# A change to a kernel

A Trainium2 kernel in Tile. Each change is traced through the code before it is run; then its result is given, and at the end why.

## The inputs

From the reference program:

~~~python
D_MODEL = 1024
BATCH = 1
SEQ = 1024
DEPTH = 2
NORM_EPS = 1e-6
GDN_HEADS = 4
GDN_HEAD_DIM = 128
GDN_WIDTH = GDN_HEADS * GDN_HEAD_DIM
GDN_CHUNK = 64
CONV_WIDTH = 4
GDN_COLS = 4 * GDN_WIDTH + 2 * GDN_HEADS
RWKV_HEADS = 8
RWKV_HEAD_DIM = 64
RWKV_WIDTH = RWKV_HEADS * RWKV_HEAD_DIM
DECAY_LORA = 64
AAA_LORA = 64
GATE_LORA = 128
RWKV_COLS = 3 * RWKV_WIDTH + DECAY_LORA + AAA_LORA + GATE_LORA
RWKV_GN_EPS = 64e-5
MIX_WIDTH = GDN_WIDTH + RWKV_WIDTH
LRU_WIDTH = D_MODEL
LRU_BLOCKS = 4
LRU_BLOCK = LRU_WIDTH // LRU_BLOCKS
LRU_C = 8.0
D_FF = -(-8 * D_MODEL // (3 * 256)) * 256
kernel_name = 'hybrid_gdn_rwkv7_rglru_block'
~~~

The reference program's inputs, by name, type and shape:

~~~text
x: float32 [1, 1024, 1024]
c: float32 [1, 1024]
norm_pre: float32 [2, 2, 1024]
norm_post: float32 [2, 2, 1024]
ada_w: float32 [2, 2, 1024, 3072]
ada_b: float32 [2, 2, 3072]
ffn_w_gate: float32 [2, 1024, 2816]
ffn_w_up: float32 [2, 1024, 2816]
ffn_w_down: float32 [2, 2816, 1024]
mix_w_in: float32 [1, 1024, 3848]
mix_w_out: float32 [1, 1024, 1024]
gdn_conv_w: float32 [1, 4, 1536]
gdn_a_log: float32 [1, 4]
gdn_dt_bias: float32 [1, 4]
gdn_norm_w: float32 [1, 128]
rwkv_mu: float32 [1, 1792]
rwkv_w0: float32 [1, 512]
rwkv_w2: float32 [1, 64, 512]
rwkv_a0: float32 [1, 512]
rwkv_a2: float32 [1, 64, 512]
rwkv_g2: float32 [1, 128, 512]
rwkv_k_k: float32 [1, 512]
rwkv_k_a: float32 [1, 512]
rwkv_r_k: float32 [1, 8, 64]
rwkv_ln_w: float32 [1, 512]
rwkv_ln_b: float32 [1, 512]
lru_w_in: float32 [1, 1024, 2048]
lru_conv_w: float32 [1, 4, 1024]
lru_conv_b: float32 [1, 1024]
lru_wa: float32 [1, 4, 256, 256]
lru_ba: float32 [1, 1024]
lru_wx: float32 [1, 4, 256, 256]
lru_bx: float32 [1, 1024]
lru_lambda: float32 [1, 1024]
lru_w_out: float32 [1, 1024, 1024]
~~~

## The kernel

This version passes the check below. Parts that the changes do not touch are left out, as marked.

~~~python
import math
from contextlib import ExitStack
from itertools import chain
import numpy as np
import concourse.bass as bass
import concourse.tile as tile
from concourse import mybir
from concourse._compat import with_exitstack
F32 = mybir.dt.float32
F32R = mybir.dt.float32r
F16 = mybir.dt.float16
BF16 = mybir.dt.bfloat16
AF = mybir.ActivationFunctionType
ALU = mybir.AluOpType
PSUM = bass.MemoryType.PSUM
DRAM = bass.MemoryType.DRAM
T, D, DFF = 1024, 1024, 2816
TH = 512
KD = D // 128
NF = DFF // 128
NORM_EPS = 1e-6
GN_EPS = 64e-5
EXPM05 = math.exp(-0.5)
MIX0 = 14
COUNTS = ((33, 24, 13), (25, 28, 25))
PARTS = ((0, 1), (1, 1), (2, 1))
PRE = 0
F_BANKS = ("mm", "mm", "es", "sb", "sa", "sa", "sa", "sb")
M_BANKS = ("mm", "mm", "es", "sa", "mm", "mm", "es", "sa")
G_TAGS = ("p",) * 6 + ("s1",) * 4 + ("cy",) * 6 + ("ar",) * 2 + ("s2",) * 2 + ("e",) * 2
NC32 = 832
G_LEVELS = 7
R_LEVELS = 6
NC16 = 128 + 64 + G_LEVELS * 128 + R_LEVELS * 64 + 512
def make_constants():
    p = np.arange(128)[:, None]
    f = np.arange(128)[None, :]
    f64 = np.arange(64)[None, :]
    q = p % 64
    ident = (p == f)
    ones = np.ones((128, 128))
    blk = (p // 64 == f // 64)
    incl = (p <= f)
    below = (p > f)
    bk = np.concatenate([q < f64, q <= f64], 1)
    i64 = (q == f64)
    reset = np.broadcast_to(np.arange(512)[None, :] % 64 != 0, (128, 512))
    parts = [ident, ones, blk, incl, below, bk, i64]
    lev = [ident, i64]
    for n in range(G_LEVELS):
        s = 1 << n
        lev.append((p // (2 * s) == f // (2 * s)) & ((p // s) % 2 == 1) & ((f // s) % 2 == 0))
    for n in range(R_LEVELS):
        s = 1 << n
        lev.append((q // (2 * s) == f64 // (2 * s)) & ((f64 // s) % 2 == 1) & ((q // s) % 2 == 0))
    return np.concatenate([np.asarray(a, np.float32) for a in parts + lev + [reset]], 1)
class Block:
    def __init__(self, ctx, tc, a, out, dbg=None):
        self.ctx, self.tc, self.nc, self.a, self.out = ctx, tc, tc.nc, a, out
        self.dbg = dbg or {}
        self.n = 0
        self.run()
    def nm(self, s):
        self.n += 1
        return f"{s}_{self.n}"
    def pool(self, name, space=None):
        if space is None:
            return self.ctx.enter_context(self.tc.tile_pool(name=name, bufs=1))
        return self.ctx.enter_context(self.tc.tile_pool(name=name, bufs=1, space=space))
    def t(self, tag, shape, dt=F32, bufs=None):
        return self.pools[tag][0].tile(list(shape), dt, name=self.nm(tag), tag=tag, bufs=bufs or self.pools[tag][1])
    def tags(self, pool, **bufs):
        for k, b in bufs.items():
            self.pools[k] = (pool, b)
    def mm(self, out, lhsT, rhs, start=True, stop=True):
        self.nc.tensor.matmul(out, lhsT=lhsT, rhs=rhs, start=start, stop=stop)
    def tr(self, out, in_, n=128):
        self.nc.tensor.transpose(out, in_, self.ident[:n, :n])
    def act(self, out, in_, func, bias=0.0, scale=1.0, accum_out=None):
        if accum_out is not None:
            return self.nc.scalar.activation(out, in_, func, bias=bias, scale=scale, accum_out=accum_out)
        return self.nc.scalar.activation(out, in_, func, bias=bias, scale=scale)
    def split(self, full, tag, eng=None):
        hi, lo = self.pair(tag)
        self.nc.vector.tensor_copy(hi, full)
        (eng or self.nc.vector).tensor_tensor(lo, full, hi, ALU.subtract)
        return hi, lo
    def rsqrt(self, ps, scale, eps_col, tag="e"):
        n = ps.shape[-1]
        s = self.t(tag, [128, n])
        self.act(s, ps, AF.Identity, bias=eps_col, scale=scale)
        y = self.t(tag, [128, n])
        self.act(y, s, AF.Abs_reciprocal_sqrt)
        q = self.t(tag, [128, n])
        self.act(q, y, AF.Square)
        self.nc.vector.scalar_tensor_tensor(s, s, -0.5, q, ALU.mult, ALU.mult)
        self.nc.vector.scalar_tensor_tensor(q, s, 1.5, y, ALU.add, ALU.mult)
        return q
    def load_w(self, w, c0, nk=KD, n=128, tag=None):
        nc = self.nc
        step = 512 // n
        out = []
        for k0 in range(0, nk, step):
            m = min(step, nk - k0)
            wf = self.t("wf", [128, step, n])[:, :m]
            nc.sync.dma_start(wf, w[k0 * 128:(k0 + m) * 128, c0:c0 + n].rearrange("(k p) c -> p k c", p=128))
            wh = self.t(tag or "wh", [128, step, n], F32R)[:, :m]
            wl = self.t(tag or "wl", [128, step, n], F32R)[:, :m]
            nc.scalar.copy(wh, wf)
            (nc.gpsimd if self.pool_lo else nc.vector).tensor_tensor(wl, wf, wh, ALU.subtract)
            out += [(wh[:, k], wl[:, k]) for k in range(m)]
        return out
    def now(self, steps):
        while True:
            try:
                next(steps)
            except StopIteration as e:
                return e.value
    def part(self, kind, steps):
        while True:
            try:
                next(steps)
            except StopIteration as e:
                return e.value
            yield kind
    def gemm_fm(self, ps, w, xs):
        self.now(self.gemm_steps(ps, w, xs))
    def gemm_steps(self, ps, w, xs):
        nk = len(xs)
        for k in range(nk):
            (wh, wl), (xh, xl) = w[k], xs[k]
            self.mm(ps, wh, xh, start=(k == 0), stop=False)
            self.mm(ps, wh, xl, start=False, stop=False)
            self.mm(ps, wl, xh, start=False, stop=(k == nk - 1))
            yield
    def run(self):
        nc, a = self.nc, self.a
        self.pools = {}
        self.bg = iter(())
        self.pool_lo = False
        self.c = self.pool("const")
        main = self.pool("main")
        self.tags(main, wf=2, wh=3, wl=3, ht=16, yx=9, sm1=6, ss=8, e=8, jk=1)
        psum = self.pool("psum", PSUM)
        self.tags(psum, mm=2, es=1, sa=3, sb=2)
        x1, x2, x3, mT = [self.dram(n) for n in ("x1", "x2", "x3", "mT")]
        with ExitStack() as self.ctx:
            self.tags(self.pool("start"), a0=6, k0=12, k1=1)
            self.setup_columns()
            xs = self.normed(a["x"][0], 0, True)
            hs, AB = self.first_h(xs)
            self.setup_constants()
            self.mixer_params(a["mix_w_in"][0])
        with ExitStack() as self.ctx:
            self.tags(self.pool("work"), p=12, ar=2, s1=8, h16=6, cy=12, s2=4, ch=6, sg=2, gp=4, st=2, gb=2, ad=3, egc=3,
                      **{f"S{i}": 1 for i in range(8)})
            hs, AB, late = self.mixer(a["x"][0], x1, mT, hs, AB)
            self.layers(hs, AB, x1, x2, x3, late)
    def pair(self, tag):
        if tag == "ar":
            u = self.t(tag, [128, 2, 512], F32R)
            return u[:, 0], u[:, 1]
        return self.t(tag, [128, 512], F32R), self.t(tag, [128, 512], F32R)
    def tick(self, n=1):
        for _ in range(n):
            next(self.bg, None)
    def drain(self):
        for _ in self.bg:
            pass
    def dram(self, name):
        return self.ctx.enter_context(self.tc.tile_pool(name="d" + name, bufs=1, space=DRAM)).tile([T, D], F32, name=name)
    def setup_constants(self):
        nc, a, c = self.nc, self.a, self.c
        k16 = c.tile([128, NC16], F16, name="k16")
        for j in range(0, NC16, 512):
            n = min(512, NC16 - j)
            st = self.t("k0", [128, 512])
            nc.sync.dma_start(st[:, :n], a["consts"][:, NC32 + j:NC32 + j + n])
            nc.vector.tensor_copy(k16[:, j:j + n], st[:, :n])
        self.id16 = k16[:, 0:128]
        self.i64h = k16[:, 128:192]
        self.glev = [k16[:, 192 + 128 * n:320 + 128 * n] for n in range(G_LEVELS)]
        o = 192 + 128 * G_LEVELS
        self.reset = k16[:, NC16 - 512:]
        self.rlev = [k16[:, o + 64 * n:o + 64 * n + 64] for n in range(R_LEVELS)]
    def setup_columns(self):
# ... lines 187 to 190 left out
        k32 = c.tile([128, 448], F32, name="k32")
        nc.sync.dma_start(k32[:, 0:128], a["consts"][:, 0:128])
        nc.sync.dma_start(k32[:, 128:448], a["consts"][:, 512:NC32])
        kr = c.tile([128, 384], F32R, name="kr")
# ... lines 195 to 202 left out
        sc = c.tile([128, 8], F32, name="sc")
        self.act(sc, pcc[:, 0:8], AF.Silu)
        self.sc = sc
        s1 = self.t("k0", [128, 128])
        nc.scalar.dma_start(s1[0:32], rows(a["norm_pre"], "l s (k p) -> (l s k) p", p=128))
        nc.scalar.dma_start(s1[32:128], rows(a["ada_b"], "l s (k p) -> (l s k) p", p=128))
        s2 = self.t("k0", [128, 128])
        spec = [("rwkv_mu", "o (k p) -> (o k) p", 14), ("rwkv_w0", "o (k p) -> (o k) p", 4),
                ("rwkv_a0", "o (k p) -> (o k) p", 4), ("rwkv_k_k", "o (k p) -> (o k) p", 4),
# ... lines 212 to 216 left out
        for name, pat, n in spec:
            src = a[name].rearrange("o (k h) d -> (o k) (h d)", h=2) if pat is None else rows(a[name], pat, p=128)
            nc.scalar.dma_start(s2[r:r + n], src)
            off[name] = r
            r += n
# ... lines 222 to 228 left out
        pc = self.t("mm", [128, 512])
        self.tr(pc[:, 0:128], s1)
        self.tr(pc[:, 128:128 + r], s2[:r], r)
        self.tr(pc[:, 256:256 + r3], s3[:r3], r3)
        cols = c.tile([128, 384], F32, name="cols")
# ... lines 234 to 240 left out
        dv = c.tile([128, 64], F32, name="dv")
# ... lines 242 to 256 left out
    def softplus_rest(self, y, n):
        nc, ts = self.nc, self.nc.vector.tensor_scalar
        d = self.t("sm1", [128, n])
        ts(d, y, 2.0, 0.0, ALU.add, ALU.add)
        nc.vector.reciprocal(d, d)
        z = self.t("sm1", [128, n])
        nc.vector.tensor_tensor(z, y, d, ALU.mult)
        z2 = self.t("sm1", [128, n])
        nc.vector.tensor_tensor(z2, z, z, ALU.mult)
        ts(d, z2, 2.0 / 17, 2.0 / 15, ALU.mult, ALU.add)
# ... lines 267 to 271 left out
    def softplus(self, x, n):
        nc = self.nc
        y = self.t("sm1", [128, n])
        self.act(y, x, AF.Abs)
        self.act(y, y, AF.Exp, scale=-1.0)
        l = self.softplus_rest(y, n)
        nc.vector.scalar_tensor_tensor(l, x, 0.0, l, ALU.max, ALU.add)
        return l
    def first_h(self, xs):
        nc = self.nc
        ab = self.c.tile([128, 32], F32, name="ab00")
        A, B = ab[:, 16:24], ab[:, 0:8]
        sums = {}
        def columns(cb):
# ... lines 286 to 288 left out
            for k0 in range(0, KD, 4):
                st = self.t("a0", [128, 4, 512])
                nc.sync.dma_start(st, self.a["ada_w"][0, 0][k0 * 128:(k0 + 4) * 128, cb * 512:(cb + 1) * 512].rearrange("(k p) c -> p k c", p=128))
                for k in range(k0, k0 + 4):
                    if k in (1, 3, 5):
                        self.mm(pr[0:1], self.sc[:, k:k + 1], st[:, k - k0], start=(k == 1), stop=(k == 5))
                    else:
                        self.ada_add(acc, st[:, k - k0], k)
            self.act(row[0:1], pr[0:1], AF.Copy)
            sums[cb] = acc, row
        def rest(cb):
            acc, row = sums.pop(cb)
            self.ada_sum(ab, acc, cb, 0, 0, row)
        part = lambda n: self.to_h(xs, A, B, range(4 * n, 4 * n + 4), ("mm", "sb"), True)
        for cb in (2, 0, 3):
            columns(cb)
# ... lines 305 to 310 left out
        return hs + part(1), (A, B)
    def ada_add(self, acc, st, k):
        nc = self.nc
        if k == 0:
            nc.vector.tensor_scalar(acc, st, self.sc[:, 0:1], 0.0, ALU.mult, ALU.add)
        else:
            nc.vector.scalar_tensor_tensor(acc, st, self.sc[:, k:k + 1], acc, ALU.mult, ALU.add)
    def ada_sum(self, ab, acc, cb, l, s, row=None):
        nc = self.nc
        nb = self.adab(l, s)
        ps = self.t("es", [128, 512])
        for m in range(4):
            self.mm(ps[:, m:m + 1], acc[:, m * 128:(m + 1) * 128], self.ones[:, 0:1], stop=row is None)
            if row is not None:
                self.mm(ps[:, m:m + 1], row[0:1, m * 128:(m + 1) * 128], self.ones[0:1, 0:1], start=False)
        nc.vector.tensor_tensor(ab[:, cb * 4:cb * 4 + 4], ps[:, 0:4], nb[:, cb * 4:cb * 4 + 4], ALU.add)
        if cb in (2, 3):
            o = 4 * cb - 8
            nc.vector.scalar_tensor_tensor(ab[:, 16 + o:20 + o], ab[:, 8 + o:12 + o], 1.0, self.pre(l, s)[:, o:o + 4], ALU.add, ALU.mult)
    def ada_steps(self, l, s, tag, blocks, res, gtag):
        nc, a = self.nc, self.a
        w = a["ada_w"][l, s]
        if 0 in blocks:
            ab = self.c.tile([128, 32], F32, name=f"ab{l}{s}")
        res["G"] = []
        for cb in blocks:
            acc = self.t(tag, [128, 512])
            for k in range(KD):
                st = self.t(tag, [128, 512])
                nc.sync.dma_start(st, w[k * 128:(k + 1) * 128, cb * 512:(cb + 1) * 512])
                self.ada_add(acc, st, k)
                yield
            if cb < 4:
                self.ada_sum(ab, acc, cb, l, s)
                if cb == 3:
                    res["A"], res["B"] = ab[:, 16:24], ab[:, 0:8]
            else:
                ps = self.t("es", [128, 512])
                o = (cb - 4) * 512
                br = self.t(tag, [128, 512])
                nc.sync.dma_start(br[0:1], a["ada_b"][l, s:s + 1, 2048 + o:2560 + o])
                nc.vector.tensor_tensor(acc[0:1], acc[0:1], br[0:1], ALU.add)
                self.mm(ps, self.ones, acc)
                wp = self.t(tag, [128, 512])
                nc.sync.dma_start(wp, a["norm_post"][l, s, o:o + 512].partition_broadcast(128))
                g = self.t(gtag, [128, 512])
                nc.vector.tensor_tensor(g, ps, wp, ALU.mult)
                res["G"].append(g)
            yield
    def load_x(self, x, t, tag="yx"):
        out = []
        for j in range(2):
            u = self.t(tag, [128, 512])
            self.nc.sync.dma_start(u, x[t * 128:(t + 1) * 128, j * 512:(j + 1) * 512])
            out.append(u)
        return out
    def rstd(self, ss):
        nc = self.nc
        r = self.t("sm1", [128, 1])
        nc.vector.tensor_tensor(r, ss[:, 0:1], ss[:, 1:2], ALU.add)
        nc.vector.tensor_scalar(r, r, 1.0 / D, NORM_EPS, ALU.mult, ALU.add)
        nc.gpsimd.tensor_tensor(r, r, self.mhalf[:, 0:1], ALU.pow)
        return r
    def square_sum(self, x, col):
        self.act(self.t("jk", [128, 512], BF16), x, AF.Square, accum_out=col)
    def normed(self, x, h, by_act=False):
        nc = self.nc
        xs = []
        for t in range(4):
            u = self.load_x(x, 4 * h + t)
            ss = self.t("sm1", [128, 2])
            for j in range(2):
                self.square_sum(u[j], ss[:, j:j + 1])
            r = self.rstd(ss)
            for j in range(2):
                if by_act:
                    self.act(u[j], u[j], AF.Copy, scale=r)
                else:
                    nc.vector.tensor_scalar(u[j], u[j], r, 0.0, ALU.mult, ALU.add)
            xs.append(u)
        return xs
    def to_h(self, xs, A, B, ks=range(KD), banks=("mm",), spread=False):
        nc = self.nc
        hs = []
        for k in ks:
            ps = self.t(banks[k % len(banks)], [128, 512])
            for t in range(4):
                self.tr(ps[:, t * 128:(t + 1) * 128], xs[t][k // 4][:, (k % 4) * 128:(k % 4) * 128 + 128])
            full = self.t("e", [128, 512])
            self.act(full, ps, AF.Identity, bias=B[:, k:k + 1], scale=A[:, k:k + 1])
            hs.append(self.split(full, "ht", nc.gpsimd if spread and k % 2 else None))
        return hs
    def prenorm(self, x, h, A, B):
        return self.to_h(self.normed(x, h), A, B)
    def down(self, lhs, w, h, x_in, x_out, Gb, banks, xtag="yx", last=False):
        nc = self.nc
        nk = w.shape[0] // 128
        ss = [self.t("ss", [128, 2]) for _ in range(4)]
        ys = [[None, None] for _ in range(4)]
        xs = None
        def prod(ps, g, w, t, k):
            (gh, gl), (wh, wl) = g, w
            sl = slice(t * 128, (t + 1) * 128)
            self.mm(ps, gh[:, sl], wh, start=(k == 0), stop=False)
            self.mm(ps, gh[:, sl], wl, start=False, stop=False)
            self.mm(ps, gl[:, sl], wh, start=False, stop=(k == nk - 1))
        def scaled(t, half):
            self.square_sum(ps[t], ss[t][:, half:half + 1])
            y = self.t("yx", [128, 512])
            nc.vector.tensor_tensor(y, ps[t], Gb[half], ALU.mult)
            ys[t][half] = y
        def finish(t):
            r = self.rstd(ss[t])
            xt = xs[t] if xs else self.load_x(x_in, 4 * h + t)
            for j in range(2):
                nc.vector.scalar_tensor_tensor(xt[j], ys[t][j], r, xt[j], ALU.mult, ALU.add)
                nc.sync.dma_start(x_out[(4 * h + t) * 128:(4 * h + t + 1) * 128, j * 512:(j + 1) * 512], xt[j])
        for half in range(2):
            ps = [self.t(banks[4 * half + t], [128, 512]) for t in range(4)]
            tail = []
            for k in range(nk):
                g = lhs(k)
                self.tick()
                in_tail = last and half == 1 and k >= nk - 7
                wp, = self.load_w(w[k * 128:(k + 1) * 128], half * 512, 1, 512, "ht" if in_tail else None)
                if in_tail:
                    tail.append((k, g, wp))
                else:
                    for t in range(4):
                        prod(ps[t], g, wp, t, k)
                if half == 1 and xtag != "yx" and k == min(nk - 1, 8):
                    xs = [self.load_x(x_in, 4 * h + t, xtag) for t in range(4)]
            for t in range(4):
                for k, g, wp in tail:
                    prod(ps[t], g, wp, t, k)
                scaled(t, half)
                if tail:
                    finish(t)
        if not last:
            for t in range(4):
                finish(t)
    def ffn(self, l, h, hs):
        nc, a = self.nc, self.a
        gs = []
        for f in range(NF):
            pg = self.t("mm", [128, 512])
            self.gemm_fm(pg, self.load_w(a["ffn_w_gate"][l], 128 * f), hs)
            pu = self.t("sa", [128, 512])
            self.gemm_fm(pu, self.load_w(a["ffn_w_up"][l], 128 * f), hs)
            g = self.t("e", [128, 512])
            self.act(g, pg, AF.Silu)
            nc.vector.tensor_tensor(g, pu, g, ALU.mult)
            gs.append(self.split(g, G_TAGS[f]))
            self.tick()
        return gs, a["ffn_w_down"][l]
    def lru(self, h, hs):
        nc, a = self.nc, self.a
        tt, stt, ts = nc.vector.tensor_tensor, nc.vector.scalar_tensor_tensor, nc.vector.tensor_scalar
        w = a["lru_w_in"][0]
        col = self.col
        E = lambda: self.t("e", [128, 512])
        if h == 0:
            n = self.t("sm1", [128, 8])
            ts(n, col["lru_lambda"], -1.0, 0.0, ALU.mult, ALU.add)
            sp = self.softplus(n, 8)
            self.cp = self.c.tile([128, 32], F32, name="cp")
# ... lines 477 to 480 left out
            self.carry = self.c.tile([128, 8], F32, name="carry")
        def branch(b):
            out = []
            for m in (2 * b, 2 * b + 1):
                ps = self.now(self.proj(w, 1024 + 128 * m, hs))
                cv = self.with_tail(ps, m, h)
                y = self.conv(ps, cv, lambda j: col["lru_conv_w"][:, 8 * j + m:8 * j + m + 1], col["lru_conv_b"][:, m:m + 1], "cy")
                out.append((y, self.split(y, "s1")))
            return out
        ys = []
        nxt = branch(0)
        for b in range(4):
# ... lines 493 to 497 left out
            for i, m in enumerate(ms):
                for out, wn, o2 in ((rs, "lru_wa", 16), (gs, "lru_wx", 24)):
                    ps = self.t("sa", [128, 512])
                    self.gemm_fm(ps, self.load_w(a[wn][0, b], 128 * i, 2), xp)
                    o = E()
                    self.act(o, ps, AF.Tanh, scale=0.5, bias=self.cp[:, o2 + m:o2 + m + 1])
                    out.append(o)
            zs = []
            for i, m in enumerate(ms):
                z = self.t("cy", [128, 512])
                ps = self.now(self.proj(w, 128 * m, hs))
                self.act(z, ps, AF.Square, scale=0.044715 ** 0.5)
                stt(z, z, 1.0, ps, ALU.add, ALU.mult)
                self.act(z, z, AF.Tanh, scale=(2 / math.pi) ** 0.5)
                stt(z, z, 1.0, ps, ALU.add, ALU.mult)
                zs.append(z)
            for i, m in enumerate(ms):
                stt(xb[i], gs[i], 1.0, xb[i], ALU.add, ALU.mult)
                self.act(gs[i], rs[i], AF.Exp, scale=self.cp[:, m:m + 1], bias=self.cp[:, m:m + 1])
                self.act(rs[i], rs[i], AF.Tanh, scale=self.cp[:, 8 + m:9 + m], bias=self.cp[:, 8 + m:9 + m])
            for r, g in zip(rs, gs):
                stt(r, g, 1.0, r, ALU.add, ALU.mult)
                stt(g, r, 2.0, r, ALU.add, ALU.mult)
                self.act(g, g, AF.Sqrt, scale=-1.0)
            for i, m in enumerate(ms):
                r, g = rs[i], gs[i]
                stt(xb[i], xb[i], 0.5, g, ALU.mult, ALU.mult)
                ts(r, r, 1.0, 0.0, ALU.add, ALU.add)
                nc.vector.tensor_tensor_scan(g, r, xb[i], 0.0 if h == 0 else self.carry[:, m:m + 1], ALU.mult, ALU.add)
                if h == 0:
                    nc.vector.tensor_copy(self.carry[:, m:m + 1], g[:, 511:512])
                stt(g, g, 0.5, zs[i], ALU.mult, ALU.mult)
                ys.append(self.split(g, "p" if m < 6 else "ar"))
        return ys, a["lru_w_out"][0]
    def layers(self, hs, AB, x1, x2, x3, late):
        out = self.out[0]
        subs = [(lambda h, hs: self.ffn(0, h, hs), x1, x2), (self.lru, x2, x3), (lambda h, hs: self.ffn(1, h, hs), x3, out)]
        ids = [(0, 1), (1, 0), (1, 1)]
        res = [dict() for _ in subs]
        for n, (body, x_in, x_out) in enumerate(subs):
            if n == 0:
                self.bg = chain(self.ada_steps(0, 1, "ad", (4, 5), res[0], "st"), self.ada_steps(1, 0, "ad", range(6), res[1], "gb"))
            else:
                self.bg = self.ada_steps(*ids[n + 1], "ad", range(6), res[n + 1], "st") if n + 1 < len(subs) else iter(())
            for h in range(2):
                self.pool_lo = n == 1
                gs, wd = body(h, hs)
                self.pool_lo = False
                if h == 0:
                    late()
                    hs = self.prenorm(x_in, 1, *AB)
                elif n + 1 < len(subs):
                    self.drain()
                    AB = res[n + 1]["A"], res[n + 1]["B"]
                    hs = self.prenorm(x_out, 0, *AB)
                self.down(lambda k: gs[k], wd, h, x_in, x_out, res[n]["G"], F_BANKS if n or h else F_BANKS[4:] + F_BANKS[:4],
                          "p", n + 1 == len(subs) and h == 1)
                late = lambda: None
    def mixer(self, x, x_out, mT, hs, AB):
        nc, a, c = self.nc, self.a, self.c
        w = a["mix_w_in"][0]
        self.tails = c.tile([128, 26, 3], F32, name="tails")
        r0, r1 = {}, {}
        self.bg = chain(self.ada_steps(0, 0, "ad", (4, 5), r0, "gb"), self.ada_steps(0, 1, "ad", range(4), r1, None))
        self.S = {}
        self.pool_lo = True
        groups = [(h, i) for h in range(2) for i in (0, 4, 1, 5, 2, 6, 3, 7)]
        half = {}
        state = {}
        def unit(n):
            h, i = groups[n]
            if i == 0:
                self.hs = self.prenorm(x, h, *AB) if h else hs
                half["sc"] = self.gdn_scalars(self.hs)
                yield 0
            if i < 4:
                steps = self.gdn(w, self.hs, half["sc"], i, h)
            else:
                if i == 4:
                    half["lora"] = yield from self.part(0, self.rwkv_lora(w, self.hs, h))
                steps = self.rwkv(w, self.hs, *half["lora"], i - 4, h)
            first = yield from self.part(0, steps)
            second = yield from self.part(1, first())
            o = yield from self.part(2, second())
            nc.sync.dma_start(mT[i * 128:(i + 1) * 128, h * 512:(h + 1) * 512], o)
        units = [unit(n) for n in range(len(groups))]
        at = [(float(n), 0, 0) for n in range(len(groups))]
        left = set(range(len(groups)))
        mixed = False
        while left:
            n = min((n for n in left if at[n][1] or not any(m in left and not at[m][1] for m in range(n))), key=lambda n: (at[n][0], n))
            tau, kind, count = at[n]
            if not mixed and tau >= MIX0:
                mixed = True
                self.drain()
                self.mix_out(0, x, x_out, mT, r0["G"], M_BANKS)
                out_AB = r1["A"], r1["B"]
                out_hs = None
            if mixed and out_hs is None and tau >= len(groups) + PRE and all(at[m][1] for m in left):
                out_hs = self.prenorm(x_out, 0, *out_AB)
            try:
                k = next(units[n])
            except StopIteration:
                left.remove(n)
                continue
            count = count + 1 if k == kind else 0
            gdn = groups[n][1] < 4
            begin, span = PARTS[k]
            at[n] = (n + begin + span * count / COUNTS[not gdn][k], k, count)
        hs, AB = out_hs, out_AB
        self.pool_lo = False
        return hs, AB, lambda: self.mix_out(1, x, x_out, mT, r0["G"], F_BANKS)
    def mix_out(self, h, x, x_out, mT, Gb, banks):
        nc = self.nc
        def lhs(k):
            u = self.t("e", [128, 512])
            nc.sync.dma_start(u, mT[k * 128:(k + 1) * 128, h * 512:(h + 1) * 512])
            return self.split(u, "p" if h == 0 else "ht")
        self.down(lhs, self.a["mix_w_out"][0], h, x, x_out, Gb, banks)
    def mixer_params(self, w):
        nc, a, c = self.nc, self.a, self.c
        g2 = c.tile([128, 512], F32, name="g2")
        nc.sync.dma_start(g2, a["rwkv_g2"][0])
        w2a2 = c.tile([128, 512], F32, name="w2a2")
        nc.sync.dma_start(w2a2[0:64], a["rwkv_w2"][0])
        nc.sync.dma_start(w2a2[64:128], a["rwkv_a2"][0])
        wab = c.tile([128, KD, 8], F32, name="wab")
        nc.sync.dma_start(wab, w[:, 2048:2056].rearrange("(k p) c -> p k c", p=128))
        wabr = c.tile([128, 2, KD, 8], F32R, name="wabr")
        nc.vector.tensor_copy(wabr[:, 0], wab)
        nc.vector.tensor_tensor(wabr[:, 1], wab, wabr[:, 0], ALU.subtract)
        hd = c.tile([128, 16], F32, name="hd")
        nc.sync.dma_start(hd[:, 0:4], a["gdn_a_log"][0].partition_broadcast(128))
        nc.sync.dma_start(hd[:, 4:8], a["gdn_dt_bias"][0].partition_broadcast(128))
        self.act(hd[:, 8:12], hd[:, 0:4], AF.Exp)
        self.g2, self.w2a2, self.wabr, self.hd = g2, w2a2, wabr, hd
    def with_tail(self, ps, idx, h):
        nc = self.nc
        cv = self.t("e", [128, 515])
        if h == 0:
            nc.vector.memset(cv[:, 0:3], 0.0)
        else:
            nc.vector.tensor_copy(cv[:, 0:3], self.tails[:, idx, :])
        self.act(cv[:, 3:515], ps, AF.Copy)
        if h == 0:
            nc.vector.tensor_copy(self.tails[:, idx, :], cv[:, 512:515])
        return cv
    def proj(self, w, c0, hs):
        ps = self.t("mm", [128, 512])
        yield from self.gemm_steps(ps, self.load_w(w, c0), hs)
        self.tick()
        return ps
    def conv(self, ps, cv, wcol, bias=0.0, tag="e"):
        nc = self.nc
        y = self.t(tag, [128, 512])
        self.act(y, ps, AF.Identity, scale=wcol(3), bias=bias)
        for j in range(3):
            nc.vector.scalar_tensor_tensor(y, cv[:, j:j + 512], wcol(j), y, ALU.mult, ALU.add)
        return y
    def head_sum(self, x, mat, scale=1.0, tag="e", bank="es", more=None):
        q = self.t(tag, [128, 512])
        self.act(q, x, AF.Square, scale=scale)
        if more is not None:
            self.nc.gpsimd.tensor_tensor(q, q, more, ALU.add)
        ps = self.t(bank, [128, 512])
        self.mm(ps, mat, q)
        return ps
    def gdn_scalars(self, hs):
        nc = self.nc
        ps = self.t("mm", [128, 512])
        wh, wl = self.wabr[:, 0], self.wabr[:, 1]
        for k in range(KD):
            self.mm(ps[0:8], wh[:, k], hs[k][0], start=(k == 0), stop=False)
            self.mm(ps[0:8], wh[:, k], hs[k][1], start=False, stop=False)
            self.mm(ps[0:8], wl[:, k], hs[k][0], start=False, stop=(k == KD - 1))
        ab = self.t("e", [128, 512])
        nc.vector.tensor_copy(ab[0:8], ps[0:8])
        pt = self.t("es", [128, 512])
        for t in range(4):
            self.tr(pt[:, t * 8:t * 8 + 8], ab[0:8, t * 128:(t + 1) * 128], 8)
        o = self.t("sg", [128, 8, 16])
        x = o[:, 0, :]
        v = lambda r: r.rearrange("p (t h) -> p t h", h=4)
# ... lines 681 to 693 left out
        nc.vector.tensor_scalar(o[:, 6, :], o[:, 1, :], 0.5, 0.0, ALU.mult, ALU.add)
        self.gp = [self.t("gp", [128, 16], F32R) for _ in range(2)]
        nc.vector.tensor_copy(self.gp[0], x)
        nc.vector.tensor_tensor(self.gp[1], x, self.gp[0], ALU.subtract)
        return o
    def gdn(self, w, hs, sc, i, h):
        q = yield from self.gdn_inputs(w, hs, i, h)
        gp = self.gp
        def first():
            c = yield from self.gdn_first(q, sc, gp, i)
            return lambda: self.gdn_second(q, sc, c, i, h)
        return first
    def gdn_inputs(self, w, hs, i, h):
        nc = self.nc
        out = []
        for n in range(3):
# ... lines 710 to 716 left out
            if n != 1:
                nc.vector.scalar_tensor_tensor(o, th, 1.0, y, ALU.add, ALU.mult)
            else:
                nc.vector.scalar_tensor_tensor(y, th, 1.0, y, ALU.add, ALU.mult)
                ss = self.head_sum(y, self.ones)
                r = self.rsqrt(ss, 1.0, self.eps[4 * NORM_EPS])
                nc.vector.tensor_tensor(o, y, r, ALU.mult)
            out.append(o)
        ps = (yield from self.proj(w, 1536 + 128 * i, hs))
        th = self.t("e", [128, 512])
# ... lines 727 to 730 left out
        nc.vector.scalar_tensor_tensor(o, th, 1.0, z, ALU.add, ALU.mult)
        out.append(o)
        return out
    def inverse(self, im, lev, nlev, first, one16, one32, prod, shape, tags):
        nc = self.nc
        pv = lambda ps: ps.rearrange("p (c n) -> p c n", n=shape[2])
        X = Z = None
        for n in range(nlev):
            lv = self.t("h16", shape, F16)
            nc.gpsimd.tensor_tensor(lv, first, lev[n].unsqueeze(1).to_broadcast(shape), ALU.mult)
            last = n == nlev - 1
            pw = self.t("sa", [128, 512])
            if n == 0:
                prod(pw, lv, None)
                yield
                X = self.t("h16", shape, F16)
                nc.vector.tensor_tensor(X, one16, pv(pw), ALU.subtract)
                Z = self.t("h16", shape, F16)
# ... lines 749 to 752 left out
            Y = self.t("h16", shape, F16)
# ... lines 754 to 759 left out
            X = self.t(tags[0] if last else "h16", shape, F32 if last else F16)
            Z = self.t(tags[1] if last else "h16", shape, F32 if last else F16)
# ... lines 762 to 766 left out
        R = self.t("s1", shape)
        nc.vector.tensor_tensor(R, one32, pv(pr), ALU.subtract)
        return X, Z, R
    def gdn_first(self, q, sc, gp, i):
# ... lines 771 to 778 left out
        bank = lambda: self.t("sa", [128, 512])
        gm = self.t("s1", S4)
        for t in range(4):
            nc.vector.tensor_scalar(gm[:, t], self.below, s(0, t), 0.0, ALU.mult, ALU.add)
        pe = bank()
        self.mm(pe, self.incl, fl(gm))
        yield
        e = self.t("s1", S4)
        self.act(e, pv(pe), AF.Exp)
        nc.vector.tensor_tensor(e, e, bc(self.below), ALU.mult)
# ... lines 789 to 792 left out
        for t in range(4):
            nc.vector.scalar_tensor_tensor(e[:, t], tl(pp, t), s(1, t), e[:, t], ALU.mult, ALU.mult)
        im = self.t("s1", S4)
        nc.gpsimd.tensor_tensor(im, e, bc(self.ident), ALU.add)
        def prod(ps, x, y):
            for t in range(4):
                self.mm(tl(ps, t), x[:, t], self.id16 if y is None else y[:, t])
        Z, X, R = yield from self.inverse(im, self.glev, G_LEVELS, e, bc(self.id16), bc(self.ident), prod, S4, ("cy", "s1"))
        pz = bank()
# ... lines 802 to 807 left out
        yield
        et = self.t("cy", S4)
        self.act(et, pv(pet), AF.Exp)
        nc.vector.tensor_tensor(et, et, bc(self.incl), ALU.mult)
        pb = bank()
        for t in range(4):
            for j in range(2):
                self.mm(tl(pb, t), gp[j][:, 4 * t + i:4 * t + i + 1].to_broadcast([128, 128]), self.inclr, start=(j == 0), stop=(j == 1))
        yield
        qe = self.t("cy", S4)
        self.act(qe, pv(pb), AF.Exp)
        nc.vector.tensor_tensor(qe, qe, pv(qT), ALU.mult)
# ... lines 820 to 827 left out
        yield
        kd = self.t("cy", S4)
        for t in range(4):
            self.act(kd[:, t], tl(pk, t), AF.Copy, scale=s(3, t))
# ... lines 832 to 834 left out
        yield
        bv = self.t("cy", S4)
        for t in range(4):
            self.act(bv[:, t], tl(pvv, t), AF.Copy, scale=s(6, t))
        return Z, et, qe, kd, bv
    def gdn_second(self, q, sc, carry, i, h):
# ... lines 841 to 844 left out
        s = lambda row, t: sc[:, row, 4 * t + i:4 * t + i + 1]
        o = self.t("s2", [128, 512])
        if h == 0:
            S = self.t(f"S{i}", [128, 128])
            nc.vector.memset(S, 0.0)
            self.S[i] = S
        for t in range(4):
            S = self.S[i]
            pc = self.t("sb", [128, 512])
            self.mm(pc[:, 0:128], tl(kT, t), S)
            yield
            rhs = self.t("ch", [128, 128])
            nc.vector.scalar_tensor_tensor(rhs, pc[:, 0:128], s(5, t), bv[:, t], ALU.mult, ALU.add)
            self.mm(pc[:, 128:256], Z[:, t], rhs)
            yield
            vn = self.t("ch", [128, 128])
            nc.vector.tensor_copy(vn, pc[:, 128:256])
            self.mm(pc[:, 256:384], kd[:, t], vn)
            self.mm(pc[:, 384:512], S, qe[:, t], stop=False)
            self.mm(pc[:, 384:512], vn, et[:, t], start=False)
            nc.vector.scalar_tensor_tensor(S, S, s(4, t), pc[:, 256:384], ALU.mult, ALU.add)
            self.act(tl(o, t), pc[:, 384:512], AF.Copy)
            yield
        qq = self.t("s2", [128, 512])
        self.act(qq, qT, AF.Square, scale=128 * NORM_EPS ** 0.5)
        ss = self.head_sum(o, self.ones, 1.0, "s2", "sb", qq)
        r = self.rsqrt(ss, 1.0 / 128, self.eps[512 * NORM_EPS ** 2], "s2")
        nc.vector.tensor_tensor(o, o, r, ALU.mult)
        nc.vector.tensor_tensor(o, o, zT, ALU.mult)
        return o
    def shifted(self, ps, idx, j, h, tag):
        nc = self.nc
        cv = self.with_tail(ps, idx, h)
        y = self.t(tag, [128, 512])
        self.act(y, ps, AF.Identity, scale=self.omu[:, j:j + 1])
        nc.vector.scalar_tensor_tensor(y, cv[:, 2:514], self.col["rwkv_mu"][:, j:j + 1], y, ALU.mult, ALU.add)
        return y
    def rwkv_lora(self, w, hs, h):
        nc = self.nc
        wdad = self.shifted((yield from self.proj(w, 2056 + 1536, hs)), 24, 12, h, "st")
        self.act(wdad[0:64], wdad[0:64], AF.Tanh)
        sgd = self.shifted((yield from self.proj(w, 2056 + 1664, hs)), 25, 13, h, "st")
        self.act(sgd, sgd, AF.Tanh, scale=0.5)
        nc.vector.tensor_scalar(sgd, sgd, 0.5, 0.5, ALU.mult, ALU.add)
        return sgd, wdad
    def rwkv_inputs(self, w, hs, sgd, wdad, p, h):
# ... lines 891 to 895 left out
        E = lambda: self.t("e", [128, 512])
# ... lines 897 to 905 left out
        G = E()
# ... lines 907 to 910 left out
        self.act(G, G, AF.Exp, scale=-1.0)
        egc = self.t("egc", [128, 8])
        nc.vector.tensor_copy(egc, eg[:, :, 64])
        k = self.shifted((yield from self.proj(w, 2056 + 512 + 128 * p, hs)), 12 + 4 + p, 4 + p, h, "e")
        ss = self.head_sum(k, self.blk, cl(self.col["rwkv_k_k"]))
        rn = self.rsqrt(ss, 1.0, self.eps[NORM_EPS])
        stt(rn, k, cl(self.col["rwkv_k_k"]), rn, ALU.mult, ALU.mult)
        ar = self.t("ar", [128, 8, 2, 64])
        tt(ar[:, :, 0, :], c8(rn), eg[:, :, 0:64], ALU.mult)
        kf = E()
        ts(kf, ta, cl(self.hka), cl(self.oka), ALU.mult, ALU.add)
# ... lines 922 to 928 left out
        r = self.shifted((yield from self.proj(w, 2056 + 128 * p, hs)), 12 + p, p, h, "e")
        tt(ar[:, :, 1, :], c8(r), eg[:, :, 1:65], ALU.mult)
        stt(r, r, cl(self.col["rwkv_r_k"]), k, ALU.mult, ALU.mult)
        pb = self.t("es", [128, 512])
# ... lines 933 to 935 left out
        tt(bo, pb, v, ALU.mult)
        return ar, bt, kt, v, bo, egc
    def rwkv(self, w, hs, sgd, wdad, p, h):
        q = yield from self.rwkv_inputs(w, hs, sgd, wdad, p, h)
        def first():
            c = yield from self.rwkv_first(q)
            return lambda: self.rwkv_second(q, c, sgd, p, h)
        return first
    def rwkv_first(self, q):
        nc = self.nc
        ar, bt, kt, v, bo, egc = q
        S8 = [128, 8, 64]
        c8 = lambda x: x.rearrange("p (c n) -> p c n", n=64)
# ... lines 949 to 951 left out
        def each(ps, f, g, n=64):
            for c in range(8):
                for j in hh:
                    self.mm(ps[j, c * n:c * n + n], f(j, c), g(j, c))
        def masked(x, tags):
            lo, hi = self.t(tags[0], S8), self.t(tags[1], S8)
            for c0 in (0, 4):
                ps = bank()
                for c in range(4):
                    for j in hh:
                        self.mm(ps[j, c * 128:c * 128 + 128], x[j, (c0 + c) * 64:(c0 + c) * 64 + 64], ar[j, c0 + c])
                yield
                pv = ps.rearrange("p (c n) -> p c n", n=128)
# ... lines 965 to 968 left out
        def turned(x, tag):
            ps = bank()
            each(ps, lambda j, c: x[j, c * 64:c * 64 + 64], lambda j, c: self.ident[j, j])
            yield
            y = self.t(tag, S8)
            nc.scalar.copy(y, c8(ps))
            return y
        ab, abq = yield from masked(bt, ("s1", "cy"))
        im = self.t("s1", S8)
        nc.gpsimd.tensor_tensor(im, ab, bc(self.i64), ALU.add)
        def prod(ps, x, y):
            each(ps, lambda j, c: x[j, c], (lambda j, c: self.i64h[j]) if y is None else (lambda j, c: y[j, c]))
        X, Z, R = yield from self.inverse(im, self.rlev, R_LEVELS, ab, bc(self.i64h), bc(self.i64), prod, S8, ("s1", "cy"))
        pz = bank()
        prod(pz, R, Z)
        yield
        nc.vector.tensor_tensor(Z, Z, c8(pz), ALU.add)
        vtk = yield from turned(v, "s1")
        ktk = yield from turned(kt, "s1")
        ak, akq = yield from masked(kt, ("s1", "s1"))
        pu = bank()
        each(pu, lambda j, c: ak[j, c], lambda j, c: vtk[j, c])
        yield
        u = self.t("cy", S8)
        nc.scalar.copy(u, c8(pu))
        py = bank()
        each(py, lambda j, c: vtk[j, c], lambda j, c: akq[j, c])
        yield
        yv = self.t("cy", S8)
        nc.scalar.copy(yv, c8(py))
        pk = bank()
        each(pk, lambda j, c: ktk[j, c], lambda j, c: vtk[j, c])
        yield
        kv = self.t("cy", S8)
        nc.vector.tensor_tensor(kv, c8(pk), egc.unsqueeze(2).to_broadcast(S8), ALU.mult)
        btk = yield from turned(bt, "cy")
        return Z, abq, btk, u, yv, kv
    def rwkv_second(self, q, carry, sgd, p, h):
        nc = self.nc
        ar, bt, kt, v, bo, egc = q
        Z, abq, btk, u, yv, kv = carry
        stt = nc.vector.scalar_tensor_tensor
        hh = [slice(0, 64), slice(64, 128)]
        yT = self.t("s2", [128, 512])
        key = 4 + p
        if h == 0:
            S = self.t(f"S{key}", [128, 64])
            nc.vector.memset(S, 0.0)
            self.S[key] = S
        for c in range(8):
            S = self.S[key]
            cs = slice(c * 64, c * 64 + 64)
            pc = self.t("sb", [128, 512])
            for j in hh:
                self.mm(pc[j, 0:64], ar[j, c, 0], S[j])
            yield
            se = self.t("ch", [128, 64])
            stt(se, S, egc[:, c:c + 1], kv[:, c], ALU.mult, ALU.add)
            rhs = self.t("ch", [128, 64])
            nc.vector.tensor_tensor(rhs, pc[:, 0:64], u[:, c], ALU.add)
            for j in hh:
                self.mm(pc[j, 64:128], Z[j, c], rhs[j])
            yield
            sa = self.t("ch", [128, 64])
            nc.vector.tensor_scalar(sa, pc[:, 64:128], -1.0, 0.0, ALU.mult, ALU.add)
            for j in hh:
# ... lines 1035 to 1046 left out
        ss = self.head_sum(yT, self.blk, 1.0, "s2", "sb")
# ... lines 1048 to 1056 left out
INS = ["x", "c", "norm_pre", "norm_post", "ada_w", "ada_b", "ffn_w_gate", "ffn_w_up", "ffn_w_down",
# ... lines 1058 to 1062 left out
def block_kernel(ctx, tc, ins, out, dbg=None):
    Block(ctx, tc, ins, out, dbg)
_INS = INS
_OUTS = [((1, T, D), "float32")]
def kernel(**inputs):
# ... lines 1068 to 1071 left out
    for name in INS + ["consts"]:
        arr = np.ascontiguousarray(make_constants() if name == "consts" else inputs[name])
        arrays[f"in_{name}_dram"] = arr
        aps[name] = nc.dram_tensor(f"in_{name}_dram", arr.shape, mybir.dt.from_np(arr.dtype), kind="ExternalInput").ap()
    out = nc.dram_tensor("out_0_dram", (1, T, D), F32, kind="ExternalOutput").ap()
# ... lines 1077 to 1081 left out
~~~

## The check

Each version is built for the chip and then run in the instruction-level simulator with its race detector on. The run must end, and the outputs must be finite and agree with the reference within bounds. A version can fail by a data race, a semaphore race, a deadlock, NaN or inf, wrong values, a read of memory that it has not written, or a refusal by the build. The simulator fills memory that was never written with NaN and refuses most reads of bytes that still belong to an earlier tile. Tile gives a tile its slot at its first write; tiles of one tag take their slots in the order in which the code first writes them, while other ready work may be reordered; a deadlock over slots is found when the kernel is built. The race detector takes semaphore waits and drains, with what follows from them, as order. Queue order serves between TensorE's matmuls and transposes, except in the row-tile case below; on another engine it does not order a compute instruction's write after an earlier compute instruction's read, whatever the distance. It also counts as data races, when nothing orders them, two engines on one PSUM bank and 32-partition quadrant, reads included; two matmuls from different row tiles of one tiling mode into one bank and quadrant; and two Pool instructions in which different Q7 cores both read or both write the same 16 partitions, the cores being counted from each operand's start partition. A wait on an engine's compute instruction covers its earlier compute instructions. Most reads of SBUF or PSUM bytes last written under another tensor's name are refused, padding included.

## Change 1, to the kernel above

~~~diff
--- before.py
+++ after.py
@@ -23,7 +23,7 @@
 EXPM05 = math.exp(-0.5)
 MIX0 = 14
 COUNTS = ((33, 24, 13), (25, 28, 25))
-PARTS = ((0, 1), (1, 1), (2, 1))
+PARTS = ((0, 1), (1, 1.2), (2.2, 1.3))
 PRE = 0
 F_BANKS = ("mm", "mm", "es", "sb", "sa", "sa", "sa", "sb")
 M_BANKS = ("mm", "mm", "es", "sa", "mm", "mm", "es", "sa")
@@ -140,7 +140,7 @@
         self.pool_lo = False
         self.c = self.pool("const")
         main = self.pool("main")
-        self.tags(main, wf=2, wh=3, wl=3, ht=16, yx=9, sm1=6, ss=8, e=8, jk=1)
+        self.tags(main, p=20, wf=2, wh=3, wl=3, ht=16, sm1=6, ss=8, e=8, jk=1)
         psum = self.pool("psum", PSUM)
         self.tags(psum, mm=2, es=1, sa=3, sb=2)
         x1, x2, x3, mT = [self.dram(n) for n in ("x1", "x2", "x3", "mT")]
@@ -152,7 +152,7 @@
             self.setup_constants()
             self.mixer_params(a["mix_w_in"][0])
         with ExitStack() as self.ctx:
-            self.tags(self.pool("work"), p=12, ar=2, s1=8, h16=6, cy=12, s2=4, ch=6, sg=2, gp=4, st=2, gb=2, ad=3, egc=3,
+            self.tags(self.pool("work"), ar=2, s1=8, h16=6, cy=12, s2=6, ch=5, sg=2, gp=4, st=2, gb=2, ad=3, egc=3,
                       **{f"S{i}": 1 for i in range(8)})
             hs, AB, late = self.mixer(a["x"][0], x1, mT, hs, AB)
             self.layers(hs, AB, x1, x2, x3, late)
@@ -357,7 +357,7 @@
                 nc.vector.tensor_tensor(g, ps, wp, ALU.mult)
                 res["G"].append(g)
             yield
-    def load_x(self, x, t, tag="yx"):
+    def load_x(self, x, t, tag="p"):
         out = []
         for j in range(2):
             u = self.t(tag, [128, 512])
@@ -402,7 +402,7 @@
         return hs
     def prenorm(self, x, h, A, B):
         return self.to_h(self.normed(x, h), A, B)
-    def down(self, lhs, w, h, x_in, x_out, Gb, banks, xtag="yx", last=False):
+    def down(self, lhs, w, h, x_in, x_out, Gb, banks, xtag="p", last=False):
         nc = self.nc
         nk = w.shape[0] // 128
         ss = [self.t("ss", [128, 2]) for _ in range(4)]
@@ -416,7 +416,7 @@
             self.mm(ps, gl[:, sl], wh, start=False, stop=(k == nk - 1))
         def scaled(t, half):
             self.square_sum(ps[t], ss[t][:, half:half + 1])
-            y = self.t("yx", [128, 512])
+            y = self.t("p", [128, 512])
             nc.vector.tensor_tensor(y, ps[t], Gb[half], ALU.mult)
             ys[t][half] = y
         def finish(t):
@@ -438,7 +438,7 @@
                 else:
                     for t in range(4):
                         prod(ps[t], g, wp, t, k)
-                if half == 1 and xtag != "yx" and k == min(nk - 1, 8):
+                if half == 1 and xtag != "p" and k == min(nk - 1, 8):
                     xs = [self.load_x(x_in, 4 * h + t, xtag) for t in range(4)]
             for t in range(4):
                 for k, g, wp in tail:
~~~

### Trace

1. Hunks in order.
 - `PARTS` becomes `((0, 1), (1, 1.2), (2.2, 1.3))`. It alters the `tau` values by which `mixer` interleaves its units.
 - The main pool drops `yx=9` and gains `p=20`.
 - The work pool drops `p=12`; `s2` goes from 4 to 6 and `ch` from 6 to 5.
 - `load_x` and `down` now default to tag "p".
 - `scaled` writes `y` into "p".
 - The prefetch test becomes `xtag != "p"`.

2. `PARTS`. `at[n] = (n + begin + span * count / COUNTS[not gdn][k], k, count)` picks which generator steps next. A unit's second part now begins at 2.2 instead of 2 and lasts longer, so more units overlap. Within a unit the order of instructions does not change. Two units of the same head meet through `self.S[i]`: head i of half 0 is group 2i for GDN (2p + 1 for RWKV), and half 1 is eight groups later. Its second part runs from n+2.2 to about n+3.5, well before n+8+2.2, so the state order holds. How many "p", "cy" and "s1" tiles are live in the overlap depends on `gdn_inputs`, `rwkv_inputs` and the first and second parts, which are partly left out. That stays open.

3. Space, in bytes per partition.
 - New main pool: p 40960, wf 4096, wh 6144, wl 6144, ht 32768, sm1 about 384, ss 256 with 32-byte padding, e 8 × 2080 = 16640, jk 1024. The sum is 108416.
 - New work pool: ar 8192, s1 16384, h16 6144, cy 24576, s2 12288, ch 2560, sg 1024, gp 256, st 4096, gb 4096, ad 6144, egc 96, S0 to S7 3072. The sum is 88928.
 - Printed constants: k32 1792, k16 3968, kr 1536, sc 32, cols 1536, dv 256, four ab tiles 512, cp 128, carry 32, tails 320, g2 2048, w2a2 2048, wab 256, wabr 512, hd 64. The sum is 15040.
 - The total is 212384 against 208 KiB = 212992, the figure the Trainium skill gives on its SBUF page as usable after the descriptor scratch. About 600 bytes remain.
 - The net growth is 1536: −2048 from 21 to 20 slots, +4096 from `s2`, −512 from `ch`. Further constants may be allocated in the left-out lines of `setup_columns`, so the fit is likely but not certain.
 - In the start scope, a0 49152 and k0 24576 plus `k1` replace the work pool's 88928, so that scope is not the peak unless `k1` exceeds 15200.

4. `ch=5`. In `gdn_second` each trip writes `rhs` and `vn`, and both are dead by the end of the trip. In `rwkv_second` the printed trip writes `se`, `rhs` and `sa`. Two second parts may interleave. Does one fewer slot close a cycle? `rhs` is released by a matmul into `pc[:, 128:256]` that needs no later `ch` tile. `se` may outlive `sa`, and its reader is in left-out lines. Nothing printed shows five tiles held while a sixth is needed. `s2=6` only adds room.

5. The prefetch test. `layers` passes "p" as `xtag`, and `mix_out` takes the default, also "p". So `xtag != "p"` is never true, `xs` stays None, and every `finish(t)` runs `self.load_x(x_in, 4 * h + t)` itself. Is `x_in` still the right data? Yes, it is the same DRAM tile and the same rows. No value changes; only the point of the load moves.

6. What `down` holds in "p" when `last` is false. `scaled(t, half)` runs for half 0, t = 0..3, then for half 1, t = 0..3, so eight `y` tiles exist before `for t in range(4): finish(t)`. Each is read only in `finish`, by `scalar_tensor_tensor(xt[j], ys[t][j], r, xt[j], ...)`. The first `finish` must therefore get at least one more slot, for `xt[0]`, before any `y` can go. After `xt[0]` is there, the j = 0 instruction frees `ys[0][0]`, and `xt[1]` can take that slot. The need is 8 + 1 = 9. That matches the old `yx=9`, so the count agrees with the passing code.

7. Now what else sits in "p" at those moments. Under the old code the nine were a tag of their own. In `layers`, n = 0, h = 0, the order is `gs, wd = body(h, hs)`, then `late()`, then `hs = self.prenorm(x_in, 1, *AB)`, then `self.down(lambda k: gs[k], ...)`. `body` is `ffn(0, 0, hs)`. `G_TAGS` begins `("p",) * 6`, and `split` calls `pair`, which makes two tiles for "p". So `gs[0]` to `gs[5]` occupy 12 "p" slots, and their readers are the matmuls of the `down` that comes after `late()`.

8. `late` is `lambda: self.mix_out(1, x, x_out, mT, r0["G"], F_BANKS)`. Its `lhs` splits into "ht" because h is 1, so it adds no "p" there. Its `down` writes eight `y` tiles: 12 + 8 = 20, every slot. `finish(0)` then calls `load_x`, whose first DMA needs slot 21. Old code: 12 of 12 in "p" and 9 of 9 in "yx", 21 together, so it went through.

9. Can any of the 20 be freed without that DMA? The eight `y` cannot: `ys[0][0]` needs `xt[0]`, which is the blocked tile, and the others need later `xt` tiles of the same tag, which are first written after it.

10. Can the 12 `gs` tiles be freed by running the FFN's `down` early, since ready work may be reordered? In half 0 its banks are `F_BANKS[4:]`, that is sa, sa, sa, sb, and those matmuls could run ahead. But each `gs[k]` is read again in half 1, whose banks are `F_BANKS[:4]` = mm, mm, es, sb. The "mm" tiles of that half come after the eight "mm" tiles that `prenorm` writes in `to_h`. Those transposes read `xs` from `normed`, which come from `load_x` in "p", written after the blocked tile. So t = 0 of half 1 cannot read `gs[0]` to `gs[5]`, and all 12 stay held. Also, `scaled` of half 0 needs a "p" tile behind the blocked one. The cycle is closed: `load_x` waits for a slot, the slots wait for `finish` or the FFN `down`, and both wait for `load_x`.

11. Other `down` calls, briefly. For n = 0, h = 1 the FFN's `down` reads its `gs` in half 1 before `finish`; 8 `y` + 2 `xt` fit once `gs` is consumed. Before that, 12 `gs` + 4 `y` of half 0 are 16, which fits. `prenorm` between body and `down` takes 8 "p" tiles beside 12, which is exactly 20. `mix_out(0)` puts pairs in "p" beside the mixer's own tiles, whose number is in left-out lines.

12. Weighing. The space total is tight with some 600 bytes left, and unseen constants could turn it into a refusal. The slot cycle in steps 7 to 10 rests on printed lines alone and on no timing: 21 tiles must be live in a tag of 20. The forecast is a deadlock over "p" found when the kernel is built, at the first `load_x` in the `mix_out(1)` that runs between `ffn(0, 0)` and its `down`.

Verdict before the run: it deadlocks (chance of passing: 4 in 100).

### Result

The version deadlocked.

~~~text
DeadlockException: Deadlock detected!
Tile p_3242_15065 (needed by I-15066, InstDMACopy from kernel.py::364) is waiting for a slot of tag 'p' of pool 'main' (bufs=20); all of that tag's slots are held by p_2711_12792, p_2712_12793, p_2730_12877, p_2731_12878, p_2748_12961, p_2749_12962, p_2766_13045, p_2767_13046, p_2784_13129, p_2785_13130, p_2802_13213, p_2803_13214, p_3165_14807, p_3167_14811, p_3169_14815, p_3171_14819, p_3234_15047, p_3236_15051, p_3238_15055, p_3240_15059.
Tile ad_3434_15826 (needed by I-15829, InstTensorScalarPtr from kernel.py::315) is waiting for a slot of tag 'ad' of pool 'work' (bufs=3); all of that tag's slots are held by ad_3382_15610, ad_3429_15804, ad_3435_15827.
Tile wh_3437_15832 (needed by I-15834, InstTensorCopy from kernel.py::109) is waiting for a slot of tag 'wh' of pool 'main' (bufs=3); all of that tag's slots are held by wh_3421_15762, wh_3425_15783, wh_3432_15810.
Tile wf_3444_15872 (needed by I-15873, InstDMACopy from kernel.py::106) is waiting for a slot of tag 'wf' of pool 'main' (bufs=2); all of that tag's slots are held by wf_3436_15830, wf_3440_15851.
Tile es_3427_15799 (needed by I-15803, InstMatmult from kernel.py::76) is waiting for a slot of tag 'es' of pool 'psum' (bufs=1); all of that tag's slots are held by es_3417_15755.
If the tiles on a line above must be live at the same time, raise bufs= for their tag or give some of them another tag.
  line 1077, in kernel: with tile.TileContext(nc) as tc:
~~~

## Trying a fix

Steps 7 to 10 found it. The DMA into `p_3242_15065`, in `load_x`, is the 21st claim on `bufs=20`: twelve holders, `p_2711` to `p_2803`, are the pairs `gs[0]` to `gs[5]`, and eight, `p_3165` to `p_3240`, are `y` tiles. Moving one pair to the enlarged `s2` mends it without new space.

~~~diff
--- before.py
+++ after.py
@@ -28,5 +28,5 @@
 F_BANKS = ("mm", "mm", "es", "sb", "sa", "sa", "sa", "sb")
 M_BANKS = ("mm", "mm", "es", "sa", "mm", "mm", "es", "sa")
-G_TAGS = ("p",) * 6 + ("s1",) * 4 + ("cy",) * 6 + ("ar",) * 2 + ("s2",) * 2 + ("e",) * 2
+G_TAGS = ("p",) * 5 + ("s1",) * 4 + ("cy",) * 6 + ("ar",) * 2 + ("s2",) * 3 + ("e",) * 2
 NC32 = 832
 G_LEVELS = 7
~~~

`ffn` now keeps 10 tiles in `p`; eight `y` and two `xt` make 20. `s2` takes three pairs, exactly its six slots, after the mixer's last use of it. `G_TAGS` still has 22 entries and no pool grows. In `lru` the 12 `p` tiles are read before the second four `y` are needed, and its `prenorm` adds eight, making 20. The left-out lines and a race hidden behind the deadlock remain as risks; a pass is likely. Chance of passing: 84 in 100.

The patched version passed the check.

The run confirms that moving one pair of each `ffn` call from "p" to "s2" is enough; the version was not run on a chip. The patch cures the fault and keeps each line of the change. It gives up the two spare "s2" slots during the FFN. The prefetch stays off, since `xtag != "p"` is false both for the "p" that `layers` passes and for the default that `mix_out` takes.

## Why change 1 failed

The rule comes from the message: a tile waits while all slots of its tag are held. Here the eight `y` tiles are freed only by `finish`, which first needs one more tile of the same tag, and the six pairs of `ffn(0, 0)` wait for the second half of a `down` written after `late()`, which cannot run ahead, because its "mm" tiles follow those of `prenorm`, and `prenorm` needs "p" tiles first written after the blocked one.

Before the change the two groups could not meet: `p=12` held the pairs, and `yx=9` held the eight `y` tiles and the next `xt`. The message's lines for "ad", "wh", "wf" and "es" are likely work queued behind the same stop.

On a chip. The build stops while the instructions are being ordered, so no program exists and nothing reaches a chip.

The trace in hindsight. Steps 7 to 10 hold and decided it. Step 6 recounts to 9, equal to the old `yx=9`, and step 3 recounts to 212384, with little left of about 208 KiB. Steps 2, 3 and 4 left doubts on left-out lines (the unit overlap, further constants, the readers of `se`). The patched version keeps `PARTS`, `p=20`, `s2=6` and `ch=5` as the change set them and passes, so for the check those doubts close, and the tight space was no fault there.

To carry over. When two tags are merged into one pool tag, add up the tiles of both that are live at the same point in the written order, including those that wait through a call in between (here `late()`), and require room for the next tile whose write frees the others. Leave out only tiles whose last readers can run without any tile that is first written later in the full tag.
